# A change to a kernel

A Trainium2 kernel in raw Bass. Each change is traced through the code before it is run; then its result is given, and at the end why.

## The inputs

From the reference program:

~~~python
D_MODEL = 1024
BATCH = 1
SEQ = 512
DEPTH = 1
HG_HEADS = 4
HG_HEAD_K = 128
HG_HEAD_V = 128
HG_KEY = HG_HEADS * HG_HEAD_K
HG_VAL = HG_HEADS * HG_HEAD_V
GLA_HEADS = 4
GLA_HEAD_K = 64
GLA_HEAD_V = 128
GLA_KEY = GLA_HEADS * GLA_HEAD_K
GLA_VAL = GLA_HEADS * GLA_HEAD_V
GLA_GATE_RANK = 16
GLA_GATE_NORMALIZER = 16.0
MIX_WIDTH = HG_VAL + GLA_VAL
IN_SPLITS = (HG_KEY, HG_KEY, HG_VAL, HG_VAL, GLA_KEY, GLA_KEY, GLA_VAL, GLA_GATE_RANK, GLA_VAL)
IN_WIDTH = sum(IN_SPLITS)
CHUNK = 64
PEER_HEADS = 8
PEER_N_KEYS = 128
PEER_N_EXPERTS = PEER_N_KEYS * PEER_N_KEYS
PEER_QUERY_DIM = 256
PEER_HALF = PEER_QUERY_DIM // 2
PEER_TOPK = 16
PEER_BLOCK = 128
EPS = 1e-6
D_MIX = D_MODEL
HEAD_DIM = 64
RET_WIDTH = D_MIX // 2
SB_WIDTH = D_MIX - RET_WIDTH
N_RET_HEADS = RET_WIDTH // HEAD_DIM
N_SB_HEADS = SB_WIDTH // HEAD_DIM
RET_CHUNK = 128
SB_BLOCK = 128
ROPE_BASE = 10000.0
IN_COLS = 4 * RET_WIDTH + 3 * SB_WIDTH
N_KEYS = 128
N_EXPERTS = N_KEYS * N_KEYS
def setup_inputs(seed=0):
    out = dict(first_inputs(seed))
    for name, value in second_inputs(seed + 1).items():
        if name != "x":
            out[name + "_2"] = value
    return out
def setup_inputs(seed=0):
    import zlib
    import numpy as np
    out = dict(_drawn_inputs(seed))
    spreads = {}
    factors = {'hg_lower_logits': 3.486,
     'hg_norm_g': 2.736,
     'sb_q_gain_2': 2.977,
     'sb_k_gain_2': 3.081,
     'gla_norm_g': 3.164,
     'norm2_g': 2.691}
    for name, (base, spread) in spreads.items():
        noise = np.random.default_rng([zlib.crc32(name.encode()), seed]).standard_normal(out[name].shape)
        drawn = base * np.exp(spread * noise) if base else spread * noise
        out[name] = __import__('jax').numpy.asarray(drawn.astype(out[name].dtype))
    for name, factor in factors.items():
        out[name] = (out[name] * factor).astype(out[name].dtype)
    return out
~~~

## The kernel

This version passes the check below. Parts that the changes do not touch are left out, as marked.

~~~python
from contextlib import ExitStack
import numpy as np
import concourse.bass as bass
from concourse import mybir
F32 = mybir.dt.float32
BF16 = mybir.dt.bfloat16
U32 = mybir.dt.uint32
I32 = mybir.dt.int32
ALU = mybir.AluOpType
ACT = mybir.ActivationFunctionType
AX_X = mybir.AxisListType.X
P = 128
D = 1024
KC = D // P
SEQ = 512
NT = SEQ // P
SEC = 512
CHUNK = 64
EPS = 1e-6
NH, TOPK, NKEY = 8, 16, 128
SLOTS = NH * TOPK
GATHERED = (0, 1)
DENSE = (2, 3)
# ... lines 24 to 26 left out
UV = 4
# ... lines 28 to 31 left out
AHEAD = 16
# ... lines 33 to 37 left out
EARLY_HEADS = 6
# ... lines 39 to 46 left out
def constants():
# ... lines 48 to 53 left out
    rest = float(np.float32(TWO_PI - split))
# ... lines 55 to 65 left out
    }, (split, rest, float(np.float32(TWO_PI - split - rest)))
# ... lines 67 to 71 left out
def vector_batches(layer, q, n):
    return (layer * QUARTERS + q) * BATCHES + n - scalar_batches(layer, q, n)
# ... lines 74 to 80 stand in the diff
    return 0 if e < 0 else min(LATER, 2 * e + 4 + min(4, e // 2))
def spreads_due(e):
    return 0 if e < 0 else -(-batches_due(e + 1) // 4)
def copies_due(e):
# ... lines 85 to 101 stand in the diff
    for pe, other in room:
        done += max(0.0, share * pe - other)
        table.append(done)
    return [FIRST_UNITS + round((4 * GROUPS - FIRST_UNITS) * v / done) for v in table]
UNITS = unit_table()
def units_due(e):
    return FIRST_UNITS if e < 0 else UNITS[min(e, len(UNITS) - 1)]
# ... lines 109 to 125 left out
        self.eng, self.sem, self.n = eng, sem, 0
# ... lines 127 to 131 left out
class Seen:
    def __init__(self, eng):
        self.eng, self.n = eng, {}
    def next(self, sem, by=1):
        self.n[sem.name] = self.n.get(sem.name, 0) + by
        self.eng.wait_ge(sem, self.n[sem.name])
def build(nc, a, out, mod_dram, x_dram, two_pi):
    with ExitStack() as ctx:
        def sb(name, cols, dt=F32):
            return ctx.enter_context(nc.sbuf_tensor(name, [P, cols], dt))[:, :]
        def sem(name):
            return ctx.enter_context(nc.semaphore(name))
# ... lines 144 to 147 left out
        hT_ = sb("hT", NT * D)
        hT = hT_.rearrange("p (k n) -> p k n", k=KC)
# ... lines 150 to 155 stand in the diff
        tmp = sb("tmp", 12 * 256 + 128)
        srow = sb("srow", 1024)
# ... lines 158 to 163 left out
        qT = part(big, 0, 12).rearrange("p (g n) -> p g n", g=6)
        kT = part(big, 12, 12).rearrange("p (g n) -> p g n", g=6)
        cum = part(big, 24, 12).rearrange("p (g n) -> p g n", g=6)
        v1 = part(big, 36, 16).rearrange("p (m t n) -> p m t n", m=2, t=NT)
        sg1 = modm[:, 0:4096].rearrange("p (m t n) -> p m t n", m=2, t=NT)
        NQK = len(IN_TILE) + 2
        qk = [part(big, 52 + 2 * n, 2) for n in range(6)] + [modm[:, 4096 + 512 * n:4608 + 512 * n] for n in range(3)]
# ... lines 171 to 174 left out
        w_low = rows[:, 2, 0:KC * 16].rearrange("p (k n) -> p k n", k=KC)
# ... lines 176 to 179 left out
        keysT = part(big, 32, 8).rearrange("p (m n) -> p m n", m=16)
        qst = [part(big, 40 + 2 * b, 2) for b in range(2)]
        hn_, x_ = [v.rearrange("p t d -> p (t d)") for v in (hn, x)]
        scores = [part(big, 0, 8), part(hn_, 8, 8), part(big, 16, 8), part(big, 24, 8)]
        late_scores = part(big, 16, 16).rearrange("p (t n) -> p t n", t=2)
# ... lines 185 to 194 left out
        idf = part(modm, 22.25, 0.5)
# ... lines 196 to 211 left out
        idx = part(tmp, 4, 1, U32)
# ... lines 213 to 253 left out
        top_ = sb("chosen", 1024)
        ia = [part(top_, 0, 0.5), part(big, 46, 0.5)]
        ib = [part(top_, 0.5, 0.5), part(big, 46.5, 0.5)]
        bv = [part(big, 9, 0.5)] + [part(top_, 1 + 0.5 * (b % 2), 0.5) for b in (0, 1, 0)]
        bp = [part(big, 9.5, 0.5, U32)] + [part(top_, 2 + 0.5 * (b % 2), 0.5, U32) for b in (0, 1, 0)]
        gT = part(top_, 3, 1)
        y_dense = [psum[:, n * D:(n + 1) * D] for n in range(len(DENSE))]
        sticks = lev_[:, 0:3 * P].rearrange("p (m n) -> p m n", m=3)
        ada_b = [part(tmp, 6 + 2 * b, 2) for b in range(2)]
        ada_sum = [part(top_, 2 * b, 2) for b in range(2)] + [x[:, 3, b * SEC:(b + 1) * SEC] for b in range(2)]
# ... lines 264 to 268 left out
        x_again = [sem(f"x_landed_again{b}") for b in range(2)]
        gain_in, ident_in = sem("first_gain_landed"), sem("identity_landed")
# ... lines 271 to 277 stand in the diff
        ada_zeroed, ada_used = sem("ada_b_zeroed"), sem("ada_w_used")
        pj_done = sem("projected")
# ... lines 280 to 301 left out
        sc_done = sem("keys_scored")
        sc_used = sem("key_scores_copied")
        top_ready = sem("experts_chosen")
# ... lines 305 to 320 left out
        picks_ready = sem("dense_picks_ready")
        picks_turned = sem("dense_picks_turned")
        picks_copied = sem("dense_picks_copied")
        x_stored, x_back = sem("x_stored"), sem("x_back")
        ub_in = [sem(f"u_block_landed{b}") for b in range(UV)]
        vb_in = [sem(f"v_block_landed{b}") for b in range(UV)]
# ... lines 327 to 332 left out
        out_done = sem("out_stored")
        def cols(w, k):
# ... lines 335 to 344 stand in the diff
        layer_keys = [a["keysT"], a["keysT_2"]]
        block = ctx.enter_context(nc.Block())
        @block.sync
# ... lines 348 to 356 stand in the diff
                    sp.wait_ge(blk_done, at - UV + 1)
                sp.dma_start(ub[e % UV], layer_uT[layer][:, e * D:(e + 1) * D].rearrange("p (k n) -> p k n", k=KC))\
                    .then_inc(ub_in[e % UV], 16)
            def second_block(layer, e):
                at = layer * NKEY + e
                if e >= UV:
                    sp.wait_ge(blk_summed, at - UV + 1)
                sp.dma_start(vb[e % UV], layer_v[layer][e * P:(e + 1) * P, :]).then_inc(vb_in[e % UV], 16)
            def set_x_aside(layer):
                sp.wait_ge(src_ready, 12 if layer == 0 else 40)
                for n, t in enumerate(DENSE):
                    sp.dma_start(x_dram[n * P:(n + 1) * P, :], x[:, t, :]).then_inc(x_stored, 16)
            def expert_blocks(layer):
                for e in range(UV, AHEAD + UV):
                    first_block(layer, e)
                for e in range(NKEY):
                    if e + AHEAD + UV < NKEY:
                        first_block(layer, e + AHEAD + UV)
                    if e + UV < NKEY:
                        second_block(layer, e + UV)
                    if e == NKEY - 24:
                        sp.wait_ge(ga_used, (layer + 1) * QUARTERS * BATCHES)
                        sp.wait_ge(x_stored, 32 * (layer + 1))
                        for n, t in enumerate(DENSE):
# ... lines 381 to 385 left out
            load_section(0)
            load_section(1)
            with nc.allow_non_contiguous_dma(reason="a few hundred values, one to a partition"):
                sp.dma_start(ccol[:, 0:KC], a["c_2"].rearrange("(k p) -> p k", p=P)).then_inc(cst_in, 16)
# ... lines 390 to 401 left out
            def ada_section(n):
                at = slice(n * SEC, (n + 1) * SEC)
# ... lines 404 to 414 left out
            for n in range(12):
                ada_section(n)
                if n == 4:
                    load_section(2)
                if n == 10:
                    load_section(3)
            load_section(4)
            sp.wait_ge(ada_used, 4 * 12)
            sp.dma_start(rows[:, 1, :], a["norm2_g"].partition_broadcast(P)).then_inc(row_in, 16)
            for n in range(5, 8):
                load_section(n)
# ... lines 426 to 428 left out
            load_section(8)
            sp.wait_ge(pv_done, 8)
            for t in range(2, NT):
# ... lines 432 to 454 stand in the diff
            sp.dma_start(srow[:, 512:576], a["sb_q_gain_2"].partition_broadcast(P)).then_inc(row_in, 16)
            sp.dma_start(srow[:, 576:640], a["sb_k_gain_2"].partition_broadcast(P)).then_inc(row_in, 16)
            sp.dma_start(srow[:, 640:704], a["sb_out_gain_2"].partition_broadcast(P)).then_inc(row_in, 16)
# ... lines 458 to 464 stand in the diff
                    sp.wait_ge(wt_ready, NT * (h - 1))
# ... lines 466 to 482 stand in the diff
                sp.dma_start(out[t * P:(t + 1) * P, :], x[:, t, :]).then_inc(out_done, 16)
            sp.wait_ge(out_done, 16 * NT)
        @block.tensor
        def _(pe):
            seen = Seen(pe)
            n_out, n_tr, n_sec = [0], [0], [0]
            def next_bank():
                n = n_out[0]
                n_out[0] += 1
                b = bank_of(n)
                if uses(b, n):
                    pe.wait_ge(pj_free[b], uses(b, n))
                return ps[b]
# ... lines 496 to 503 stand in the diff
                    bank = next_bank()
                    for k in range(KC):
                        last = nc.tensor.matmul(bank, hT[:, k, t * P:(t + 1) * P], w[:, k, :], start=k == 0, stop=k == KC - 1)
                    last.then_inc(pj_done, 1)
            def project_columns():
                w = section()
                for c in range(SEC // P):
                    bank = next_bank()
                    for k in range(KC):
                        last = nc.tensor.matmul(bank, w[:, k, c * P:(c + 1) * P], hT[:, k, :], start=k == 0, stop=k == KC - 1)
                    last.then_inc(pj_done, 1)
            def transpose4(blocks):
# ... lines 516 to 519 left out
                for b, s in enumerate(blocks):
# ... lines 521 to 525 left out
            def transpose_tokens():
                for t in range(NT):
                    seen.next(src_ready)
# ... lines 529 to 531 left out
            def mixed_to_queries():
                base = n_tr[0] // 2
                w = [section() for s in range(2)]
                def turn_tile(t):
                    seen.next(src_ready)
# ... lines 537 to 539 left out
                for t in range(NT):
# ... lines 541 to 544 left out
                    for s in range(2):
                        bank = next_bank()
                        for k in range(KC):
                            last = nc.tensor.matmul(bank, hT[:, k, t * P:(t + 1) * P], w[s][:, k, :],
                                                    start=k == 0, stop=k == KC - 1)
                        last.then_inc(pj_done, 1)
                    if t >= 2:
                        turn_tile(t - 2)
                for t in range(NT - 2, NT):
                    turn_tile(t)
# ... lines 555 to 581 stand in the diff
                if e >= 2:
                    pe.wait_ge(blk_gelu, at - 1)
                for k in range(KC):
                    last = nc.tensor.matmul(ps[4 + e % 2][:, 0:ND], ub[e % UV][:, k, :], hT[:, k, ND:SEQ],
                                            start=k == 0, stop=k == KC - 1)
                last.then_inc(blk_done, 1)
            def second_product(layer, e):
                at = layer * NKEY + e
                pe.wait_ge(vb_in[e % UV], 16 * (at // UV + 1))
                pe.wait_ge(blk_ready, at + 1)
                for n in range(len(DENSE)):
                    for c in range(2):
                        last = nc.tensor.matmul(y_dense[n][:, c * 512:(c + 1) * 512], zg[e % ZG][:, n * P:(n + 1) * P],
                                                vb[e % UV][:, c * 512:(c + 1) * 512], start=e == 0, stop=e == NKEY - 1)
                last.then_inc(blk_summed, 1)
            def turn_picks(layer, n):
                pe.wait_ge(picks_ready, len(DENSE) * layer + n + 1)
                for r, v in enumerate((ia[n], ib[n], gate[:, DENSE[n] * SLOTS:(DENSE[n] + 1) * SLOTS])):
                    last = nc.tensor.transpose(ps[6 + n][:, r * P:(r + 1) * P], v, ident)
                last.then_inc(picks_turned, 1)
            def gates_of_batch(layer, q, n):
# ... lines 603 to 607 left out
                if n % 4 == 0:
                    pe.wait_ge(ga_ready, m + 1)
                    if q == 0 and n < 8:
                        pe.wait_ge(picks_copied, len(DENSE) * (layer + 1))
                    else:
                        pe.wait_ge(ga_copied, m - 1)
                for j in range(BATCH):
                    t = n % 4 * BATCH + j
                    for r in range(3):
                        last = nc.tensor.matmul(ps[6 + n // 4 % 2][:, t * QA:(t + 1) * QA], hits[n % HITS][:, j * P:(j + 1) * P],
# ... lines 618 to 629 stand in the diff
                    gates_of_batch(layer, 0, n)
                    for e in range(blocks_before(n), blocks_before(n + 1)):
                        first_product(layer, e)
                for e in range(NKEY):
                    if e + AHEAD < NKEY:
                        first_product(layer, e + AHEAD)
                    second_product(layer, e)
                    for n in range(batches_due(e - 1), batches_due(e)):
# ... lines 638 to 643 left out
            def chunk(i):
                if i % NT == 0:
                    first_w[0] = section()
                w, bank, c = first_w[0], next_bank(), slice(i % NT * P, (i % NT + 1) * P)
                for k in range(KC):
                    lhs, rhs = (w[:, k, c], hT[:, k, :]) if i // NT in (0, 1, 3) else (hT[:, k, c], w[:, k, :])
                    last = nc.tensor.matmul(bank, lhs, rhs, start=k == 0, stop=k == KC - 1)
                last.then_inc(pj_done, 1)
# ... lines 652 to 656 left out
            for i in range(ALONE + 1):
                chunk(i)
                if i == 1:
                    pe.wait_ge(cst_in, 16 * 13)
                    for k in range(KC):
# ... lines 662 to 721 left out
            def project_and_turn():
                w = section()
                for t in range(NT):
# ... lines 725 to 727 left out
                    last.then_inc(pj_done, 1)
# ... lines 729 to 745 left out
            for b in range(2):
                pe.wait_ge(pj_free[b], uses(b, n_out[0]))
# ... lines 748 to 794 left out
        def _(act):
            seen, step, steps = Seen(act), Chain(act, c_act), Chain(act, c_spread)
            n_out, n_tr = [0], [0]
            def projected():
                n = n_out[0]
                n_out[0] += 1
                act.wait_ge(pj_done, n + 1)
                return ps[bank_of(n)], pj_free[bank_of(n)]
            def skip(k):
                n_out[0] += k
            def turned(dst):
# ... lines 806 to 808 left out
                nc.scalar.activation(dst, ps[2 + n % 2].rearrange("p (c n) -> p c n", c=4), ACT.Copy).then_inc(tr_free[n % 2], 1)
# ... lines 810 to 833 left out
            nc.scalar.activation(ccol[:, KC:2 * KC], ccol[:, 0:KC], ACT.Silu).then_inc(act_to_dve, 1)
            seen.next(dve_to_act)
            nc.scalar.activation(lb3[:, 3:5, :], lb3[:, 0:2, :], ACT.Exp).then_inc(act_to_dve, 1)
            def take(i):
                bank, free = projected()
# ... lines 839 to 854 left out
                last.then_inc(free, 1)
            def modulation(n):
# ... lines 857 to 861 left out
                nc.scalar.activation(mod_row, ps[7][0:1, :], ACT.Copy).then_inc(ada_copied, 1)
# ... lines 863 to 878 left out
            for i in range(ALONE + 1):
                take(i)
                if i == 1:
                    seen.next(low_done)
                    nc.scalar.activation(glow, ps[4][0:16, :], ACT.Copy).then_inc(low_copied, 1)
# ... lines 884 to 896 left out
            for h in range(8):
# ... lines 898 to 903 left out
                nc.scalar.activation(st[:, 2, 3 * P:4 * P], ps[3][:, P:2 * P], ACT.Copy).then_inc(far_copied, 1)
# ... lines 905 to 911 left out
                for n, i in enumerate(chunks_of_head(h)):
# ... lines 913 to 920 left out
            def mixed_to_queries(layer):
                def turn_tile(t):
                    for b in range(2):
                        turned(hT[:, 4 * b:4 * b + 4, t * P:(t + 1) * P])
                def tile_squares(t):
                    skip(2)
                    for b in range(2):
                        act.wait_ge(pj_free[b], uses(b, n_out[0]))
# ... lines 929 to 939 left out
                for t in range(NT - 2, NT):
                    turn_tile(t)
# ... lines 942 to 960 stand in the diff
                    .then_inc(act_to_dve, 1)
            def copy_picks(layer, n):
                act.wait_ge(picks_turned, len(DENSE) * layer + n + 1)
                cols = slice(n * P, (n + 1) * P)
                nc.scalar.activation(nibT[:, cols], ps[6 + n][:, P:2 * P], ACT.Copy, scale=-1.0)
                nc.scalar.activation(iaT[:, cols], ps[6 + n][:, 0:P], ACT.Copy)
                nc.scalar.activation(gT[:, cols], ps[6 + n][:, 2 * P:3 * P], ACT.Copy).then_inc(picks_copied, 1)
            def block_gelu(layer, e):
                at = layer * NKEY + e
                if e >= ZG:
                    act.wait_ge(blk_summed, at - ZG + 1)
                act.wait_ge(blk_done, at + 1)
                nc.scalar.activation(zg[e % ZG], ps[4 + e % 2][:, 0:ND], ACT.Gelu).then_inc(blk_gelu, 1)
            def hit_batch(layer, q, n):
                at = (layer * QUARTERS + q) * BATCHES + n
                if n == 0:
                    act.wait_ge(picks_copied, len(DENSE) * (layer + 1))
# ... lines 978 to 984 left out
            def copy_gates(layer, q, m):
                act.wait_ge(ga_used, 4 * ((layer * QUARTERS + q) * WIDES + m + 1))
                if q:
                    act.wait_ge(blk_ready, layer * NKEY + (q - 1) * QA + 2 * m + 2)
                nc.scalar.activation(gates[q % 2][:, :, 2 * m:2 * m + 2, :],
                                     ps[6 + m % 2].rearrange("p (j i a) -> p a j i", a=QA, i=8), ACT.Copy).then_inc(ga_copied, 1)
            def group_gelu(layer, g):
                at = layer * 2 * GROUPS + g
# ... lines 993 to 1006 stand in the diff
                kind, g = unit(u)
                if kind == "u":
                    group_gelu(layer, g)
            def dense_acts(layer):
                for n in range(BATCHES):
# ... lines 1012 to 1014 left out
                        copy_gates(layer, 0, n // 4 - 1)
# ... lines 1016 to 1023 stand in the diff
                for e in range(blocks_before(BATCHES - 5), AHEAD):
                    block_gelu(layer, e)
                for u in range(first_units(BATCHES - 6), FIRST_UNITS):
                    unit_gelu(layer, u)
                for e in range(NKEY):
                    for u in range(units_due(e - 2), units_due(e - 1)):
                        unit_gelu(layer, u)
                    if e and e + AHEAD - 1 < NKEY:
                        block_gelu(layer, e + AHEAD - 1)
                    for n in range(batches_due(e) if e else 0, batches_due(e + 1)):
# ... lines 1034 to 1036 left out
                    if e and pieces_due(e - 2) <= EXP_PIECE < pieces_due(e - 1):
                        gate_exp(1)
                    if layer == 0 and e and units_due(e - 2) < 2 * GROUPS + 1 <= units_due(e - 1):
                        seen.next(x_ready)
                        squares(0)
                if layer == 0:
                    for t in (1, 2, 3):
                        seen.next(x_ready)
# ... lines 1045 to 1049 left out
            seen.next(dve_to_act)
# ... lines 1051 to 1061 left out
            for t in range(NT):
                bank, free = projected()
                nc.scalar.activation(rv[:, t, :], bank, ACT.Copy).then_inc(free, 1)
            for t in range(NT):
                bank, free = projected()
                nc.scalar.activation(rg[:, t, :], bank, ACT.Silu).then_inc(free, 1)
            for dst in (sqT, skT):
                for t in range(NT):
                    bank, free = projected()
# ... lines 1071 to 1075 left out
            for t in range(NT):
                bank, free = projected()
                nc.scalar.activation(sv[:, t, :], bank, ACT.Copy).then_inc(free, 1)
# ... lines 1079 to 1114 left out
        def _(dve):
            seen, step, chosen = Seen(dve), Chain(dve, c_dve), Chain(dve, c_top)
            picks, spreads = Chain(dve, c_picks), Chain(dve, c_first)
            n_out = [0]
            tt, ts, stt = nc.vector.tensor_tensor, nc.vector.tensor_scalar, nc.vector.scalar_tensor_tensor
# ... lines 1120 to 1123 left out
            def projected():
                n = n_out[0]
                n_out[0] += 1
                dve.wait_ge(pj_done, n + 1)
                b = bank_of(n)
                return ps[b], pj_free[b], uses(b, n + 1)
            def skip(k):
                n_out[0] += k
# ... lines 1132 to 1298 left out
            for t in range(NT):
                hv, shape = by_head(hn[:, t, :], 8, P)
                step(tt(hv, hv, spread(rs[:, t * 8:t * 8 + 8], shape), ALU.mult))
                for m in range(2):
                    half = hn[:, t, m * 512:(m + 1) * 512]
# ... lines 1304 to 1309 left out
            for t in range(NT):
                for s in range(2):
                    bank, free, _ = projected()
                    xs = x[:, t, s * SEC:(s + 1) * SEC]
                    dve.wait_ge(x_again[t // 2], 32)
                    tt(xs, xs, bank, ALU.add).then_inc(free, 1)
# ... lines 1316 to 1337 left out
            def head_experts(t, p):
                step = chosen
                yield from top16(step, [(scores[t][:, (4 * p + m) * NKEY:(4 * p + m + 1) * NKEY], tv[:, m, :],
                                         ti[t][:, (4 * p + m) * TOPK:(4 * p + m + 1) * TOPK]) for m in range(4)])
                all_done(step)
                rows_ = tv.rearrange("p (h s) k -> p h s k", s=2)
                for i, count, wide, at in ((0, 1, 16, 0), (1, 3, 8, 16), (4, 4, 4, 40), (8, 8, 1, 56)):
                    shape = [P, 2, count, wide]
                    step(tt(cand[:, :, at:at + count * wide].rearrange("p h (i j) -> p h i j", j=wide),
                            rows_[:, :, 0, i:i + count].unsqueeze(3).to_broadcast(shape),
                            rows_[:, :, 1, 0:wide].unsqueeze(2).to_broadcast(shape), ALU.add), 3)
                yield
                at = [(2 * p + n) * TOPK for n in range(2)]
                all_done(step)
                yield from top16(step, [(cand[:, n, :], bv[t][:, at[n]:at[n] + TOPK], bp[t][:, at[n]:at[n] + TOPK])
                                        for n in range(2)])
                all_done(step)
            def numbers(t, h0, h1):
                step, count = picks, h1 - h0
                at, slots = h0 * TOPK, count * TOPK
                c = slice(at, at + slots)
                by_place = lambda v: v[:, c].rearrange("p (k h) -> p h k", h=count)
                by_head_ = lambda v: v[:, c].rearrange("p (h k) -> p h k", h=count)
                oh = onehot[:, 0:slots * TOPK]
                tib4 = tib[:, 2 * at:2 * (at + slots)].rearrange("p (m k h) -> p m k h", m=2, h=count)
                of_ti = ti[t][:, 2 * at:2 * (at + slots)].rearrange("p (h m k) -> p m k h", h=count, m=2)
                step(nc.vector.tensor_copy(tib4, of_ti), 1)
                step(ts(octets[:, c], bp[t][:, c], 3, None, ALU.logical_shift_right), 1)
                step(ts(fours[:, c], bp[t][:, c], 2, None, ALU.logical_shift_right), 1)
                step(ts(row_no[:, c], octets[:, c], -1.0, 0.0, ALU.add, ALU.max))
                step(stt(row_no[:, c], fours[:, c], -6.0, row_no[:, c], ALU.add, ALU.max))
                step(stt(row_no[:, c], bp[t][:, c], -48.0, row_no[:, c], ALU.add, ALU.max))
                yield
                step(ts(row_at[:, c], row_no[:, c], 8.0, 8.0, ALU.mult, ALU.add), 1)
                step(ts(row_to[:, c], row_no[:, c], 4.0, 24.0, ALU.mult, ALU.add), 1)
                step(stt(row_at[:, c], row_no[:, c], 16.0, row_at[:, c], ALU.mult, ALU.min), 1)
                step(stt(row_to[:, c], row_no[:, c], 48.0, row_to[:, c], ALU.add, ALU.min))
                step(tt(row_at[:, c], row_at[:, c], row_to[:, c], ALU.min), 1)
                step(nc.vector.tensor_copy(by_place(of_first), by_head_(row_no)))
                step(tt(by_place(of_second), by_head_(bp[t]), by_head_(row_at), ALU.subtract))
                yield
                for m, (of, dst) in enumerate(((of_first, ia), (of_second, ib))):
                    shape = [P, TOPK, slots // 32, 32]
                    step(tt(oh.rearrange("p (k r s) -> p k r s", k=TOPK, s=32),
                            of[:, c].rearrange("p (r s) -> p r s", s=32).unsqueeze(1).to_broadcast(shape),
                            place_no.unsqueeze(2).to_broadcast(shape), ALU.is_equal))
                    oh4 = oh.rearrange("p (k j h) -> p k j h", k=TOPK, h=count)
                    step(tt(oh4, oh4, tib4[:, m].unsqueeze(2).to_broadcast([P, TOPK, TOPK, count]), ALU.mult))
                    for k in (8, 4, 2):
                        step(tt(oh[:, 0:k * slots], oh[:, 0:k * slots], oh[:, k * slots:2 * k * slots], ALU.add))
                    step(tt(dst[t % 2 if t in DENSE else 0][:, c], oh[:, 0:slots], oh[:, slots:2 * slots], ALU.add))
                    yield
            def gate_parts(t):
# ... lines 1391 to 1405 stand in the diff
                    step(nc.vector.tensor_reduce(total[:, h], g, AX_X, ALU.add), 1)
                all_done(step)
                step(nc.vector.reciprocal(share, total))
# ... lines 1409 to 1439 stand in the diff
                dve.wait_ge(picks_copied, len(DENSE) * (layer + 1))
                for q in range(QUARTERS):
                    spreads(ts(first_no[q], iaT, float(-q * QA), None, ALU.add), 3)
# ... lines 1443 to 1449 left out
                def first_keys(q, m):
                    at = (layer * QUARTERS + q) * WIDES + m
                    c = slice(m * WIDE, (m + 1) * WIDE)
# ... lines 1453 to 1469 left out
                def weigh_block(e):
                    at = layer * NKEY + e
                    q, j = divmod(e, QA)
                    if j == 0:
                        dve.wait_ge(ga_copied, (layer * QUARTERS + q + 1) * WIDES)
# ... lines 1475 to 1488 stand in the diff
                    weigh_block(e)
                for e in range(NKEY):
                    if e + WEIGHED < NKEY:
                        weigh_block(e + WEIGHED)
# ... lines 1493 to 1499 stand in the diff
                dve.wait_ge(x_back, 32 * (layer + 1))
                for n, t in enumerate(DENSE):
                    finish_tile(layer, t, y_dense[n])
                if layer == 0:
                    seen.next(ss_done, NT)
                    rstd(NT, D)
                    for t in range(NT):
                        step(stt(x[:, t, :], x[:, t, :], rs[:, t:t + 1], rows[:, 2, :], ALU.mult, ALU.mult), 0 if t == NT - 1 else t)
# ... lines 1508 to 1524 left out
            def add_rows(layer, g):
# ... lines 1526 to 1528 left out
                c = g // GROUPS * SLOTS + g % GROUPS * RING
# ... lines 1530 to 1552 left out
            dve.sem_inc(dve_to_act, 1)
# ... lines 1554 to 1574 left out
            for m in range(2):
                for t in range(NT):
                    bank, free, count = projected()
# ... lines 1578 to 1585 left out
                    tt(t4[:, :, 1, :], b4[:, :, 0, :], sin[:, t, :].unsqueeze(1).to_broadcast([P, 8, 32]), ALU.mult)\
                        .then_inc(free, 1)
                    dve.wait_ge(free, count)
                    tt(r, r, t3, ALU.add).then_inc(src_ready, 1)
            skip(2 * NT)
            for m in range(2):
                for t in range(NT):
                    bank, free, count = projected()
# ... lines 1594 to 1601 left out
                    tt(r3, by_head(bank, 8, 64)[0], spread(rs[:, 0:8], shape), ALU.mult).then_inc(free, 1)
                    dve.wait_ge(free, count)
# ... lines 1604 to 1630 left out
            for n in range(STICKS + LOOK):
# ... lines 1632 to 1643 left out
                if n < STICKS:
# ... lines 1645 to 1653 left out
                    stt(sv_, z_bank[n % (LOOK + 1)][:, 0:wd], 0.0, ab[n % (LOOK + 1)][:, 0:wd], ALU.max, ALU.add).then_inc(z_used, 1)
# ... lines 1655 to 1673 left out
            for t in range(NT):
                for s in range(2):
                    bank, free, count = projected()
                    cs = slice(s * SEC, (s + 1) * SEC)
                    step(tt(t3, bank, mod[:, 2, cs], ALU.mult))
                    tt(x[:, t, cs], x[:, t, cs], t3, ALU.add).then_inc(free, 1)
                    dve.wait_ge(free, count)
# ... lines 1681 to 1685 left out
        def _(pool):
            for n in range(12):
                pool.wait_ge(ada_copied, n + 1)
                nc.gpsimd.dma_start(mod_dram[:, n * SEC:(n + 1) * SEC], mod_row).then_inc(ada_stored, 16)
            def fetch(table, ring, landed, free, at, t, g):
                for b in range(RING):
                    n = RING * at + b
                    if n >= ROWS:
                        pool.wait_ge(free, n - ROWS + 1)
# ... lines 1695 to 1697 left out
            for layer in range(2):
                for n in range(4 * GROUPS):
                    kind, g = unit(n)
                    t, at = g // GROUPS, layer * 2 * GROUPS + g
                    if kind == "u":
                        pool.wait_ge(top_ready, layer * len(GATHERED) + t + 1)
# ... lines 1704 to 1733 left out
~~~

## The check

Each version is built for the chip and then run in the instruction-level simulator with its race detector on. The run must end, and the outputs must be finite and agree with the reference within bounds. A version can fail by a data race, a semaphore race, a deadlock, NaN or inf, wrong values, a read of memory that it has not written, or a refusal by the build. The simulator fills memory that was never written with NaN and refuses most reads of bytes that still belong to an earlier tile.

## Change 1, to the kernel above

~~~diff
--- before.py
+++ after.py
@@ -74,7 +74,6 @@
 PAIR_PIECES = 8
 PIECES = 5 * PAIR_PIECES + 1
 EXP_PIECE = PIECES - 5
-EARLY_PIECES = 3 * PAIR_PIECES
 FIRST_UNITS = 11
 LATER = (QUARTERS - 1) * BATCHES
 def batches_due(e):
@@ -85,17 +84,15 @@
     return 0 if e < 0 else min(LATER // 4, (e + 1) // 2 + 1)
 def blocks_before(n):
     return 8 + (AHEAD - 8) * n // BATCHES
-def first_pieces(n):
-    return min(PIECES, EARLY_PIECES + n + 1)
 def pieces_due(e):
     return min(PIECES, (e + 1) * 5 // 6)
 def first_units(n):
-    return max(0, min(FIRST_UNITS, (n - 16) // 4))
+    return max(0, min(FIRST_UNITS, n // 5))
 def unit_table():
     room = []
     for e in range(NKEY - 2):
-        pe = 3.45 * (1 + (e + AHEAD < NKEY)) + 0.72 * (batches_due(e) - batches_due(e - 1))
-        other = 0.61 + 1.38 * (spreads_due(e) - spreads_due(e - 1)) + 1.25 * (pieces_due(e) - pieces_due(e - 1))
+        pe = 3.45 * (1 + (e + AHEAD < NKEY)) + 0.37 * (batches_due(e) - batches_due(e - 1))
+        other = 0.61 + 1.69 * (spreads_due(e) - spreads_due(e - 1)) + 1.25 * (pieces_due(e) - pieces_due(e - 1))
         room.append((pe, other))
     share = ((4 * GROUPS - FIRST_UNITS) * 5.15 + sum(v[1] for v in room)) / sum(v[0] for v in room)
     done, table = 0.0, []
@@ -150,6 +147,7 @@
         w_ = sb("w", 2 * KC * SEC)
         wsec = [w_[:, s * KC * SEC:(s + 1) * KC * SEC].rearrange("p (k n) -> p k n", k=KC) for s in range(2)]
         big = sb("big", 64 * 256)
+        wsec.append(big[:, 48 * 256:64 * 256].rearrange("p (k n) -> p k n", k=KC))
         modm = sb("mod", 6 * D)
         mod = modm.rearrange("p (r d) -> p r d", r=6)
         rows = sb("rows", 3 * D).rearrange("p (r d) -> p r d", r=3)
@@ -271,7 +269,7 @@
         cst_in = sem("constants_landed")
         keys_in = sem("keys_landed")
         row_in = sem("rows_landed")
-        w_landed = [sem(f"w_landed{s}") for s in range(2)]
+        w_landed = [sem(f"w_landed{s}") for s in range(3)]
         dec_in = [sem(f"decay_landed{s}") for s in range(2)]
         ada_in = [sem(f"ada_w_landed{b}") for b in range(ADA_RING)]
         ada_row_in = [sem(f"ada_b_landed{b}") for b in range(2)]
@@ -335,10 +333,16 @@
             return [(w, s * SEC) for s in range(k)]
         w_in1 = a["w_in"]
         order = [(w_in1, at) for at in (0, 512, 1024, 2048, 2560, 1536, 3088)]
-        order += cols(a["w_out"], 2) + cols(a["peer_w_q"], 4)
-        order += cols(a["w_in_2"], 7) + cols(a["w_out_2"], 2) + cols(a["peer_w_query_2"], 4)
-        OUT_FIRST = (7, 20)
-        before = [4 * n for n in range(len(order) + 1)]
+        order += cols(a["w_out"], 2) + 2 * cols(a["peer_w_q"], 4)
+        order += cols(a["w_in_2"], 7) + cols(a["w_out_2"], 2) + 2 * cols(a["peer_w_query_2"], 4)
+        OUT_FIRST = (7, 24)
+        slot_of = [n % 2 for n in range(len(order))]
+        for first in (9, 26):
+            slot_of[first:first + 8] = [(2, 1 - slot_of[first - 1], slot_of[first - 1])[n % 3] for n in range(8)]
+        def same_slot(n):
+            return [m for m in range(n) if slot_of[m] == slot_of[n]]
+        def outputs_through(n):
+            return 4 * (n + 1) + (NT - 1 if n in OUT_FIRST else 0)
         layer_u = [a["peer_u"], a["peer_down_2"]]
         layer_v = [a["peer_v"], a["peer_up_2"]]
         layer_uT = [a["uT"], a["uT_2"]]
@@ -348,9 +352,10 @@
         def _(sp):
             def load_section(n):
                 w, at = order[n]
-                if n >= 2:
-                    sp.wait_ge(pj_done, before[n - 1] + (NT - 1 if n - 2 in OUT_FIRST else 0))
-                sp.dma_start(wsec[n % 2], w[:, at:at + SEC].rearrange("(k p) n -> p k n", p=P)).then_inc(w_landed[n % 2], 16)
+                if same_slot(n):
+                    sp.wait_ge(pj_done, outputs_through(same_slot(n)[-1]))
+                sp.dma_start(wsec[slot_of[n]], w[:, at:at + SEC].rearrange("(k p) n -> p k n", p=P))\
+                    .then_inc(w_landed[slot_of[n]], 16)
             def first_block(layer, e):
                 at = layer * NKEY + e
                 if e >= UV:
@@ -432,23 +437,24 @@
                 sp.dma_start(x[:, t, :], a["x"][t * P:(t + 1) * P, :]).then_inc(x_again[1], 16)
             sp.wait_ge(pv_used, 8)
             sp.wait_ge(ada_stored, 16 * 12)
+            load_section(9)
             sp.dma_start(keysT, layer_keys[0].rearrange("d (m n) -> d m n", m=16)).then_inc(keys_in, 16)
             sp.dma_start(rows[:, 2, :], a["norm_f_g"].partition_broadcast(P)).then_inc(keys_in, 16)
-            load_section(9)
             load_section(10)
+            load_section(11)
             set_x_aside(0)
             for e in range(UV):
                 first_block(0, e)
                 second_block(0, e)
-            for n in range(11, 13):
+            for n in range(12, 17):
                 load_section(n)
             expert_blocks(0)
             sp.wait_ge(blk_summed, NKEY)
             sp.dma_start(modm[:, 0:2 * D], mod_dram[0, 0:2 * D].partition_broadcast(P)).then_inc(first_in, 16)
             sp.dma_start(rows[:, 0, :], a["norm1_gain_2"].partition_broadcast(P)).then_inc(first_in, 16)
             sp.wait_ge(v_free, len(GATHERED) * SLOTS)
-            load_section(13)
-            load_section(14)
+            load_section(17)
+            load_section(18)
             sp.dma_start(modm[:, 2 * D:5 * D], mod_dram[0, 2 * D:5 * D].partition_broadcast(P)).then_inc(mod_in, 16)
             sp.dma_start(rows[:, 1, :], a["norm2_gain_2"].partition_broadcast(P)).then_inc(row_in, 16)
             sp.dma_start(srow[:, 0:512], a["ret_norm_gain_2"].partition_broadcast(P)).then_inc(row_in, 16)
@@ -458,7 +464,7 @@
             sp.dma_start(lev_[:, 0:3 * P], a["c_sticks"]).then_inc(row_in, 16)
             sp.wait_ge(src_ready, 16)
             sp.dma_start(rows[:, 2, :], mod_dram[0, 5 * D:].partition_broadcast(P)).then_inc(gate_in, 16)
-            for n in range(15, 20):
+            for n in range(19, 24):
                 load_section(n)
             for h in range(8):
                 if h >= 2:
@@ -466,17 +472,19 @@
                 else:
                     sp.wait_ge(blk_ready, NKEY)
                 sp.dma_start(dec[h % 2], a["c_decay"][h]).then_inc(dec_in[h % 2], 16)
-            load_section(20)
-            load_section(21)
+            load_section(24)
+            load_section(25)
             sp.wait_ge(pv_used, 8 + 16)
+            load_section(26)
             sp.dma_start(keysT, layer_keys[1].rearrange("d (m n) -> d m n", m=16)).then_inc(keys_in, 16)
-            for n in range(22, 26):
+            load_section(27)
+            load_section(28)
+            set_x_aside(1)
+            for e in range(UV):
+                first_block(1, e)
+                second_block(1, e)
+            for n in range(29, 34):
                 load_section(n)
-                if n == 22:
-                    set_x_aside(1)
-                    for e in range(UV):
-                        first_block(1, e)
-                        second_block(1, e)
             expert_blocks(1)
             for t in range(NT):
                 sp.wait_ge(out_ready, t + 1)
@@ -496,8 +504,8 @@
             def section():
                 n = n_sec[0]
                 n_sec[0] += 1
-                pe.wait_ge(w_landed[n % 2], 16 * (n // 2 + 1))
-                return wsec[n % 2]
+                pe.wait_ge(w_landed[slot_of[n]], 16 * (len(same_slot(n)) + 1))
+                return wsec[slot_of[n]]
             def project_tokens():
                 w = section()
                 for t in range(NT):
@@ -555,27 +563,28 @@
                 transposes_read()
             def queries(layer):
                 pe.wait_ge(keys_in, 16 * (2 + layer))
-                def scores_of(m):
-                    n = n_out[0] - 1 if m < 15 else n_out[0]
-                    n -= 1
+                def scores_of(m, behind):
+                    n = n_out[0] - 1 - behind
                     pe.wait_ge(pj_free[bank_of(n)], uses(bank_of(n), n + 1))
                     if m >= 4:
-                        pe.wait_ge(sc_used, 16 * layer + m - 3)
-                    for t in range(NT):
+                        pe.wait_ge(sc_used, 32 * layer + m - 3)
+                    for t in range(2):
                         last = nc.tensor.matmul(ps[4 + m % 4][:, t * P:(t + 1) * P], qst[m % 2][:, t * P:(t + 1) * P],
-                                                keysT[:, m, :], start=True, stop=True)
+                                                keysT[:, m % 16, :], start=True, stop=True)
                     last.then_inc(sc_done, 1)
-                for s in range(4):
-                    w = section()
-                    for c in range(4):
-                        bank = next_bank()
-                        for k in range(KC):
-                            last = nc.tensor.matmul(bank, w[:, k, c * P:(c + 1) * P], hT[:, k, :],
-                                                    start=k == 0, stop=k == KC - 1)
-                        last.then_inc(pj_done, 1)
-                        if 4 * s + c:
-                            scores_of(4 * s + c - 1)
-                scores_of(15)
+                for half, tokens in enumerate((slice(2 * P, 4 * P), slice(0, 2 * P))):
+                    for s in range(4):
+                        w = section()
+                        for c in range(4):
+                            m = 16 * half + 4 * s + c
+                            bank = next_bank()
+                            for k in range(KC):
+                                last = nc.tensor.matmul(bank[:, 0:2 * P], w[:, k, c * P:(c + 1) * P], hT[:, k, tokens],
+                                                        start=k == 0, stop=k == KC - 1)
+                            last.then_inc(pj_done, 1)
+                            if m:
+                                scores_of(m - 1, 1)
+                scores_of(31, 0)
             def first_product(layer, e):
                 at = layer * NKEY + e
                 pe.wait_ge(ub_in[e % UV], 16 * (at // UV + 1))
@@ -618,12 +627,12 @@
                                                 hot[n // 4 % 2][:, r, n % 4, :, j], start=r == 0, stop=r == 2)
                 last.then_inc(ga_used, 1)
             def first_experts(layer):
-                pe.wait_ge(sc_used, 16 * (layer + 1))
-                for e in range(6):
+                pe.wait_ge(sc_used, 32 * (layer + 1))
+                for e in range(3):
                     first_product(layer, e)
                 for n in range(len(DENSE)):
                     turn_picks(layer, n)
-                for e in range(6, 8):
+                for e in range(3, 8):
                     first_product(layer, e)
             def dense_experts(layer):
                 for n in range(BATCHES):
@@ -942,19 +951,22 @@
             act.wait_ge(pv_used, 8)
             mixed_to_queries(0)
             def queries(layer):
-                for m in range(17):
-                    if m < 16:
+                for m in range(33):
+                    if m < 32:
                         bank, free = projected()
                         if m >= 2:
-                            act.wait_ge(sc_done, 16 * layer + m - 1)
-                        nc.scalar.activation(qst[m % 2], bank, ACT.Copy).then_inc(free, 1)
+                            act.wait_ge(sc_done, 32 * layer + m - 1)
+                        nc.scalar.activation(qst[m % 2][:, 0:2 * P], bank[:, 0:2 * P], ACT.Copy).then_inc(free, 1)
                     if m:
-                        c = slice((m - 1) * NKEY, m * NKEY)
-                        act.wait_ge(sc_done, 16 * layer + m)
+                        c = slice((m - 1) % 16 * NKEY, ((m - 1) % 16 + 1) * NKEY)
+                        act.wait_ge(sc_done, 32 * layer + m)
                         bank = ps[4 + (m - 1) % 4]
-                        nc.scalar.activation(late_scores[:, :, c], bank[:, 256:512].rearrange("p (t n) -> p t n", t=2), ACT.Copy)
-                        nc.scalar.activation(scores[0][:, c], bank[:, 0:P], ACT.Copy)
-                        nc.scalar.activation(scores[1][:, c], bank[:, P:2 * P], ACT.Copy).then_inc(sc_used, 1)
+                        if m <= 16:
+                            last = nc.scalar.activation(late_scores[:, :, c], bank[:, 0:2 * P].rearrange("p (t n) -> p t n", t=2), ACT.Copy)
+                        else:
+                            nc.scalar.activation(scores[0][:, c], bank[:, 0:P], ACT.Copy)
+                            last = nc.scalar.activation(scores[1][:, c], bank[:, P:2 * P], ACT.Copy)
+                        last.then_inc(sc_used, 1)
             def gate_exp(t):
                 seen.next(dve_to_act)
                 nc.scalar.activation(gate[:, t * SLOTS:(t + 1) * SLOTS], gate[:, t * SLOTS:(t + 1) * SLOTS], ACT.Exp)\
@@ -993,14 +1005,14 @@
                 act.wait_ge(u_free, RING * (at + 1))
                 nc.scalar.activation(g8[g % 2], a8[g % 2], ACT.Gelu).then_inc(act_out, 1)
             def first_acts(layer):
-                block_gelu(layer, 0)
-                block_gelu(layer, 1)
                 gate_exp(DENSE[0])
-                block_gelu(layer, 2)
                 gate_exp(DENSE[1])
-                block_gelu(layer, 3)
+                for e in range(3):
+                    block_gelu(layer, e)
                 for n in range(len(DENSE)):
                     copy_picks(layer, n)
+                block_gelu(layer, 3)
+                gate_exp(0)
                 for e in range(4, 8):
                     block_gelu(layer, e)
             def unit_gelu(layer, u):
@@ -1016,8 +1028,6 @@
                     if n >= 5:
                         for e in range(blocks_before(n - 5), blocks_before(n - 4)):
                             block_gelu(layer, e)
-                    if first_pieces(n - 2) <= EXP_PIECE < first_pieces(n - 1):
-                        gate_exp(0)
                     for u in range(first_units(n - 6), first_units(n - 5)):
                         unit_gelu(layer, u)
                 copy_gates(layer, 0, WIDES - 1)
@@ -1391,15 +1401,17 @@
                 g, v = gate[:, t * SLOTS:(t + 1) * SLOTS], bv[t].rearrange("p (h k) -> p h k", k=TOPK)
                 for h0, h1 in ((0, EARLY_HEADS), (EARLY_HEADS, NH)):
                     yield g[:, h0 * TOPK:h1 * TOPK].rearrange("p (k h) -> p h k", h=h1 - h0), v[:, h0:h1, :], slice(h0, h1)
-            def last_numbers_and_gates(t):
-                step = picks
+            def start_gates(t):
                 for g, v, h in gate_parts(t):
                     last = tt(g, v, v[:, :, 0:1].to_broadcast([P, h.stop - h.start, TOPK]), ALU.subtract)
                 last.then_inc(dve_to_act, 1)
-                yield from numbers(t, EARLY_HEADS, NH)
-                if t in GATHERED:
-                    step(stt(idf, ia[0], float(NKEY), ib[0], ALU.mult, ALU.add))
-                    step(nc.vector.tensor_copy(idx[:, t * SLOTS:(t + 1) * SLOTS], idf))
+            def expert_rows(t):
+                step = picks
+                step(stt(idf, ia[0], float(NKEY), ib[0], ALU.mult, ALU.add))
+                step(nc.vector.tensor_copy(idx[:, t * SLOTS:(t + 1) * SLOTS], idf))
+                dve.sem_inc(top_ready, 1)
+            def finish_gates(t):
+                step = picks
                 total, share = ss[:, 16:16 + NH], rs[:, 16:16 + NH]
                 seen.next(act_to_dve)
                 for g, v, h in gate_parts(t):
@@ -1409,31 +1421,47 @@
                 for g, v, h in gate_parts(t):
                     step(tt(g, g, spread(share[:, h], [P, h.stop - h.start, TOPK]), ALU.mult), 1)
                 all_done(step)
-                dve.sem_inc(picks_ready if t in DENSE else top_ready, 1)
-            def tile_experts(t, first):
-                for p in range(first, 4):
+                if t in DENSE:
+                    dve.sem_inc(picks_ready, 1)
+            def tile_experts(t):
+                for p in range(4):
                     yield from head_experts(t, p)
                 yield from numbers(t, 0, EARLY_HEADS)
-                yield from last_numbers_and_gates(t)
+                start_gates(t)
+                yield from numbers(t, EARLY_HEADS, NH)
+                expert_rows(t)
+                finish_gates(t)
                 yield
+            def at_once(pieces):
+                for _ in pieces:
+                    pass
             def peer(layer):
-                skip(16)
+                skip(32)
                 step(nc.vector.tensor_copy(place_no, iota.unsqueeze(2).to_broadcast([P, TOPK, 32])))
                 step(nc.vector.tensor_copy(keyno16, keyno))
                 for p in range(4):
-                    dve.wait_ge(sc_used, 16 * layer + 4 * (p + 1))
-                    for t in DENSE + (0,) if p < 2 else DENSE:
-                        for _ in head_experts(t, p):
-                            pass
+                    dve.wait_ge(sc_used, 32 * layer + 4 * (p + 1))
+                    for t in DENSE:
+                        at_once(head_experts(t, p))
                     if p == 2:
                         for t in DENSE:
-                            for _ in numbers(t, 0, EARLY_HEADS):
-                                pass
+                            at_once(numbers(t, 0, EARLY_HEADS))
                 for t in DENSE:
-                    for _ in last_numbers_and_gates(t):
-                        pass
-                for _ in head_experts(0, 2):
-                    pass
+                    start_gates(t)
+                    at_once(numbers(t, EARLY_HEADS, NH))
+                for p in range(3):
+                    dve.wait_ge(sc_used, 32 * layer + 16 + 4 * (p + 1))
+                    at_once(head_experts(0, p))
+                for t in DENSE:
+                    finish_gates(t)
+                dve.wait_ge(sc_used, 32 * (layer + 1))
+                at_once(head_experts(0, 3))
+                start_gates(0)
+                dve.wait_ge(picks_turned, len(DENSE) * (layer + 1))
+                at_once(numbers(0, 0, EARLY_HEADS))
+                at_once(numbers(0, EARLY_HEADS, NH))
+                expert_rows(0)
+                finish_gates(0)
                 dve.wait_ge(x_stored, 32 * (layer + 1))
                 for g in range(WIDE // BATCH):
                     spreads(nc.vector.tensor_copy(key_rows[:, g], spread(keyno[:, 0:QA], [P, QA, BATCH])), 3)
@@ -1475,14 +1503,12 @@
                     dve.wait_ge(blk_gelu, at + 1)
                     z = zg[e % ZG].rearrange("p (j i) -> p j i", i=8)
                     tt(z, z, gates[q % 2][:, j, :, :], ALU.mult).then_inc(blk_ready, 1)
-                chooser = [tile_experts(0, EARLY_PIECES // PAIR_PIECES), tile_experts(1, 0)]
+                chooser = tile_experts(1)
                 for n in range(BATCHES):
                     if n % 4 == 0:
                         first_keys(0, n // 4)
                     if not by_scalar(0, n):
                         second_keys(n)
-                    for _ in range(first_pieces(n - 1), first_pieces(n)):
-                        next(chooser[0])
                     for u in range(first_units(n - 1), first_units(n)):
                         run_unit(layer, u)
                 for e in range(WEIGHED):
@@ -1493,7 +1519,7 @@
                     for m in range(spreads_due(e - 1), spreads_due(e)):
                         first_keys(1 + m // WIDES, m % WIDES)
                     for _ in range(pieces_due(e - 1), pieces_due(e)):
-                        next(chooser[1])
+                        next(chooser)
                     for n in range(units_due(e - 1), units_due(e)):
                         run_unit(layer, n)
                 dve.wait_ge(blk_summed, (layer + 1) * NKEY)
~~~

### Trace

1. Hunks in order.
- Constants: `EARLY_PIECES` and `first_pieces` go; `first_units` and the `unit_table` weights change.
- `wsec` gains a third slot on `big` columns 48*256 to 64*256.
- `w_landed` grows to three.
- `order` lists each query weight twice, with new `OUT_FIRST`, `slot_of`, `same_slot` and `outputs_through`.
- SP queue: sections are renumbered and section 9 or 26 loads before `keysT`.
- PE `section`, `queries` and `first_experts`: 32 half-width projections, banks 4 to 7 for scores, `sc_used` and `sc_done` at 32 per layer.
- ACT `queries` and `first_acts`: new order; `gate_exp(0)` moves out of `dense_acts`.
- DVE: `last_numbers_and_gates` splits into `start_gates`, `expert_rows`, `finish_gates`; tile 0 is chosen wholly before the batches; one chooser remains.

2. Slots. `order` holds 7+2+8+7+2+8 = 34 entries. `slot_of[8]` is 0, so sections 9..16 take 2,1,0,2,1,0,2,1. Sections 17..25 keep parity: 17 is slot 1, 18 is 0, 24 is 0, 25 is 1. Sections 26..33 take 2,0,1,2,0,1,2,0. Both sides use `same_slot`, so PE waits 16, 32, ... exactly as loads into that slot add up. For the first trip, section 9 has no predecessor. Section 10 waits `outputs_through(7)` = 32+3 = 35, and the interleaved pair gives section 7 its last output at 28+7 = 35. Section 11 waits 36. Section 12 waits 40, the end of section 9. Section 17 shares slot 1 with 16 and waits 68. The counts agree.

3. Could SP block ahead of something PE needs? The queue is 9, keys, 10, 11, `set_x_aside`, blocks 0..3, then 12..16. `keys_in` at 32 covers both key DMAs. Each later load waits only on a projection whose weights are already queued. `first_block` 4 and up waits `blk_done`, which needs only `sc_used` of 32 and blocks 0..3. Layer 1 queues 26, keys, 27, 28, set aside, blocks, 29..33 in the same shape. No cycle.

4. Does slot 2 overlap live data? It is 16 units, 48 to 64, and 16*256 = 4096 = `KC * SEC`, so it fits. `keysT` is 32..40, `qst` 40..44, `ia[1]` and `ib[1]` 46..47, `late_scores` 16..32, `scores[0]` 0..8. All are clear. In layer 0 `v1` reaches 52 and `qk` holds 52..64; section 9 waits `pv_used` 8, which already gated `keysT` over `v1`. The `qk` stages feed operands of those heads, so they lie upstream. What layer 1 keeps at 48..64, and where `ub`, `vb` and the number scratch live, is in left-out lines. The printed lines show no conflict.

5. PE scores. After projection m, `n_out` is base+m+1, so `scores_of(m - 1, 1)` waits for the copy of base+m-1, the right one. `scores_of(31, 0)` waits for the last. For m=4 the wait is `sc_used` 1, meaning score 0 copied out of bank 4. For m=31 it is 28, score 27, bank 7. `keysT[:, m % 16, :]` stays in range. The two matmuls of a bank each have start=True on disjoint columns and nothing accumulates, so the cleared bits do no harm.

6. ACT copies. At m=2 the wait is `sc_done` 1, so `qst[0]` has been read. Iterations 1..16 copy the first half, tokens 256..511 (tiles 2 and 3), to `late_scores`. Iterations 17..32 copy tiles 0 and 1 to `scores[0]` and `scores[1]`. The DVE waits match: dense p=3 at 16, tile 0 p=0 at 20, p=2 at 28, the last at 32. `skip(32)` keeps its projection count aligned.

7. Does the new `first_acts` order cycle with PE and DVE? ACT finishes `queries` without DVE help, then waits for two `dve_to_act`, sent by `start_gates(2)` and `(3)`. DVE's `finish_gates` receives both and raises `picks_ready`. PE product 2 needs gelu 0, which ACT issues before `copy_picks`. PE turns the picks, then product 3 needs gelu 1. ACT gelu 3 follows `copy_picks`, then `gate_exp(0)`. DVE sends that signal in `start_gates(0)`, before its own `picks_turned` wait. Product 5 needs gelu 3 and product 6 needs gelu 4, both reachable. The exponentials run 2, 3, 0, as do the finishes.

8. `ia[0]` is shared by tile 2 and the gathered tiles, since `dst[t % 2 if t in DENSE else 0]` is 0 for both. Tile 0 overwrites it early now. `dve.wait_ge(picks_turned, len(DENSE) * (layer + 1))` stands before `numbers(0, ...)`, so the transposes have finished reading. `bv[0]` sits at `big` 9, apart from `bv[2]` and `bv[3]`; `head_experts(0, p)` cannot spoil values needed by the dense gates.

9. Is `dve.sem_inc(top_ready, 1)` safe with no `all_done` ahead of it? The Trainium skill's PSUM page says a sequencer increment does not signal completion of an earlier engine instruction. `step(...)` receives an instruction already issued, so its wait can only come afterwards. A bare `step` must wait to zero outstanding, since `row_no` is read by the very next instruction after one. The last step writing `idx` is bare. The body of `Chain` is left out, but its uses point one way, so the increment follows the finished copy.

10. Earlier `top_ready` lets Pool gather sooner. `load_section(17)` waits `v_free`, so the ring appears to share the weight slots. `top_ready` follows `sc_used` 32, hence every projection, so the weights are spent. The gathered gates are multiplied on DVE after `finish_gates(0)`.

11. Tile 1 pieces: four pairs of 8, two `numbers` of 4, one final yield, 41 as `PIECES`. `EXP_PIECE` 36 still meets `start_gates`. The last piece falls at e=49. With 128 units the table stands near 54 there, short of 64 where tile 1 would begin, taking `GROUPS` as 32. `first_units` reaches 11 at n=55, and ACT's closing range starts at `first_units(58)` = 11, so none is lost.

12. Weighing: counts, slots, orders and signals all close. The riskiest access is the DMA into `big` 48..64, closed in layer 0 by `sp.wait_ge(pv_used, 8)` and in layer 1 by the 24 count, though hidden aliases leave a chance of a data race there. The forecast is a pass.

Verdict before the run: it passes the check (chance of passing: 73 in 100).

### Result

The version passed the check. It also gave the right result on a Trainium2 chip.

## Why change 1 passed

A near version failed with a data race:

~~~text
RaceCondition: Single-core race (core 0)
WRITE(chosen) without proper synchronization with prior op READ(chosen) which is PE instruction #1119, but this WRITE is only synchronized with PE instructions through #1094.
Prior Instruction I-2736 :  PE Matmult wait:S[dense_picks_ready]>=1 out=[dt.float32@psum_set+3072:[[4096, 128], [1, 128]]] in=[dt.float32@ident_set:[[128, 128], [1, 128]], dt.float32@chosen_set:[[1024, 128], [1, 128]]] start_tensor_calc=True stop_tensor_calc=True is_transpose=True tile_size=(128, 128) tile_position=(0, 0) 
[cut]
~~~

From that version to this one:

~~~diff
--- before.py
+++ after.py
@@ -1458,4 +1458,5 @@
                 at_once(head_experts(0, 3))
                 start_gates(0)
+                dve.wait_ge(picks_turned, len(DENSE) * (layer + 1))
                 at_once(numbers(0, 0, EARLY_HEADS))
                 at_once(numbers(0, EARLY_HEADS, NH))
~~~

The place that could break most easily is the move of tile 0's choosing ahead of the batches. In `numbers`, `dst[t % 2 if t in DENSE else 0]` gives tile 0 the buffers `ia[0]` and `ib[0]`, which tile 2 also uses. PE still has to transpose tile 2's values in `turn_picks`. DVE and PE are separate queues, so only a semaphore orders the write after that read. The line that does it is `dve.wait_ge(picks_turned, len(DENSE) * (layer + 1))` in front of `numbers(0, 0, EARLY_HEADS)`; PE raises `picks_turned` on the last transpose of each tile.

The near version lacks only that line. Its message names a write to `chosen` against a read by a transpose waiting on `dense_picks_ready` 1 and writing psum column 3072, which is 6*512: bank 6, n=0, r=0, so the operand is `ia[0]`. The writing instruction is cut from the message; it is likely the last add of `numbers` into `ia[0]`. The write was ordered with PE only through #1094, before #1119. The wait cannot cycle: `finish_gates` for both dense tiles and `start_gates(0)` stand ahead of it.

The rule comes from the message, and from the skill's statement that engines are unsynchronized except by semaphores.

The trace in hindsight. Step 8 decided it: it named the shared `ia[0]` and quoted the wait that the near version lacks. Step 7 closed the cycle that this wait could have made.

Step 3 is false in "which needs only `sc_used` of 32 and blocks 0..3": product 2 also needs gelu 0, and product 3 follows `turn_picks`, which needs `picks_ready`. Step 7 covers those.

The printed slot, score and piece counts recompute. Step 9's reading of `Chain`, step 10's ring, and step 11's `GROUPS` of 32, "near 54" and the 58 rest on left-out lines or a guess. The pass reports no race in step 4's slot 2 or in step 9's increment.

To carry over. When a change moves one tile's work earlier, check each scratch buffer it shares by index with another tile: the other engine's last read must be followed by a semaphore wait before the first new write.
